# A change to a kernel

A Trainium2 kernel in raw Bass. Each change is traced through the code before it is run; then its result is given, and at the end why.

## The inputs

From the reference program:

~~~python
D_MODEL = 1024
BATCH = 1
SEQ = 256
DEPTH = 2
CTX_LEN = 256
GRID_W = 64
N_DIR = 2
N_BRANCH = 3
BRANCH_WIDTH = 512
RMS_EPS = 1e-6
NEG_INF = -1e30
RWKV_HEAD = 64
RWKV_HEADS = BRANCH_WIDTH // RWKV_HEAD
RWKV_DECAY_LORA = 64
RWKV_A_LORA = 64
RWKV_V_LORA = 32
RWKV_G_LORA = 128
RWKV_LNX_EPS = 64e-5
NA_HEAD = 64
NA_HEADS = BRANCH_WIDTH // NA_HEAD
NA_WIN_R = 8
NA_WIN_C = 16
NA_QC = 16
NA_BAND = NA_QC + NA_WIN_C
NA_NCB = GRID_W // NA_QC
MLSTM_HEADS = 4
MLSTM_DQK = 64
MLSTM_DV = BRANCH_WIDTH // MLSTM_HEADS
MLSTM_CHUNK = 64
GATE_CAP = 15.0
ROPE_ROT = MLSTM_DQK // 4
ROPE_BASE = 10000.0
N_EXPERTS = 64
TOP_K = 8
N_GROUPS = 8
TOPK_GROUPS = 4
D_EXPERT = 128
D_SHARED = 256
ROUTED_SCALE = 2.5
RWKV_COLS = 3 * BRANCH_WIDTH + N_DIR * RWKV_DECAY_LORA + N_DIR * RWKV_A_LORA + RWKV_G_LORA
NA_COLS = 3 * BRANCH_WIDTH
MLSTM_QK = MLSTM_HEADS * MLSTM_DQK
MLSTM_COLS = 2 * MLSTM_QK + 2 * BRANCH_WIDTH + 2 * N_DIR * MLSTM_HEADS
GATE_COLS = N_BRANCH * D_MODEL
~~~

The reference program's inputs, by name, type and shape:

~~~text
x: float32 [1, 256, 1024]
c: float32 [1, 1024]
ctx: float32 [1, 256, 1024]
c_ctx: float32 [1024]
w_ada: float32 [2, 1024, 6144]
b_ada: float32 [2, 6144]
norm1_g: float32 [2, 1024]
norm2_g: float32 [2, 1024]
w_in: float32 [2, 1024, 8080]
rw_mu: float32 [2, 1920]
rw_w0: float32 [2, 2, 512]
rw_w2: float32 [2, 2, 64, 512]
rw_a0: float32 [2, 2, 512]
rw_a2: float32 [2, 2, 64, 512]
rw_k_k: float32 [2, 512]
rw_k_a: float32 [2, 512]
rw_r_k: float32 [2, 8, 64]
rw_g2: float32 [2, 128, 512]
rw_lnx_g: float32 [2, 512]
rw_lnx_b: float32 [2, 512]
rw_v0: float32 [1, 512]
rw_v1: float32 [1, 512, 32]
rw_v2: float32 [1, 32, 512]
na_qn_g: float32 [2, 64]
na_kn_g: float32 [2, 64]
na_rpb: float32 [2, 8, 15, 31]
ml_i_bias: float32 [2, 2, 4]
ml_f_bias: float32 [2, 2, 4]
ml_norm_g: float32 [2, 512]
w_branch: float32 [2, 3, 512, 1024]
w_out: float32 [2, 1024, 1024]
moe_router: float32 [2, 1024, 64]
moe_bias: float32 [2, 64]
moe_w_gate: float32 [2, 64, 1024, 128]
moe_w_up: float32 [2, 64, 1024, 128]
moe_w_down: float32 [2, 64, 128, 1024]
sh_w_gate: float32 [2, 1024, 256]
sh_w_up: float32 [2, 1024, 256]
sh_w_down: float32 [2, 256, 1024]
~~~

## The kernel

This version passes the check below. Parts that the changes do not touch are left out, as marked.

~~~python
from contextlib import ExitStack
import numpy as np
import concourse.bass as bass
from concourse import mybir
F32 = mybir.dt.float32
U32 = mybir.dt.uint32
ALU = mybir.AluOpType
ACT = mybir.ActivationFunctionType
AX = mybir.AxisListType
P = 128
D = 1024
KD = D // P
SEQ = 256
CTX = 256
T = CTX + SEQ
DEPTH = 2
# ... lines 17 to 26 left out
E_ROUTED = 64
E_ALL = E_ROUTED + 2
TOP_K = 8
# ... lines 30 to 32 left out
SLOTS = 128
HALF = SLOTS // 2
HEAVY = (32, 8)
ROWS_AHEAD = (6, 7)
RING = 8
# ... lines 38 to 49 left out
    at = 0
# ... lines 51 to 59 left out
    at = 0
# ... lines 61 to 72 left out
        at, n = CST[name]
# ... lines 74 to 76 left out
    half = np.arange(P) // HD
# ... lines 78 to 106 left out
    row = np.arange(P)[:, None]
# ... lines 108 to 118 left out
    def __init__(self, sem, base=0):
        self.sem = sem
        self.base = base
    def at(self, n):
        return self.base + n
# ... lines 124 to 126 left out
    def __init__(self, nc):
        self.nc, self.free, self.used, self.count = nc, [], [], 0
    def signals(self, *names, fresh=False):
        out = []
        for n in names:
            self.count += 1
            if fresh or not self.free:
                s = Signal(self.nc.alloc_semaphore(f"{n}_{self.count}"))
            else:
                s = self.free.pop(0)
            if not fresh:
                self.used.append(s)
            out.append(s)
        return out
# ... lines 141 to 143 left out
    def cst(self, name, rows=P):
        at, n = CST[name]
        return self.cst_sb[0:rows, at:at + n]
    def par(self, l, name, rows=P):
        at, n = PAR[name]
# ... lines 149 to 154 left out
    at, g = {2: (1, "n1"), 3: (1, "n1"), 8: (4, "n2"), 9: (4, "n2")}[b]
    for s in range(2):
        last = dve.scalar_tensor_tensor(
            out=k.mod[:, l, s, b * 4:(b + 1) * 4], in0=k.mod[:, l, s, b * 4:(b + 1) * 4], scalar=1.0,
            in1=k.par(l, g)[:, b * 4 - at * KD:(b + 1) * 4 - at * KD], op0=ALU.add, op1=ALU.mult)
# ... lines 160 to 162 left out
AHEAD = tuple(sum(p) for p in PLAN)
# ... lines 164 to 177 left out
        last = pe.matmul(out, k.gate_ring[:, v % k.slots, c], h[:, c], start=c == 0, stop=c == KD - 1)
# ... lines 179 to 191 left out
def stage_start(nc, k, x, h, pr):
# ... lines 193 to 198 left out
    with ExitStack() as ctx:
        tmp = ctx.enter_context(nc.sbuf_tensor("start_tmp", [P, KD, T], F32))
        rstd = ctx.enter_context(nc.sbuf_tensor("start_rstd", [P, T], F32))
        ring = ctx.enter_context(nc.sbuf_tensor("ada_ring", [P, 2, KD, 512], F32))
        cv = ctx.enter_context(nc.sbuf_tensor("cv", [P, KD, 2], F32))
        sg = ctx.enter_context(nc.sbuf_tensor("cv_sig", [P, KD, 2], F32))
        row = ctx.enter_context(nc.sbuf_tensor("mod_row", [P, 2, P], F32))
        psS = ctx.enter_context(nc.psum_tensor("start_ps", [P, 512], F32))
        ps = ctx.enter_context(nc.psum_tensor("mod_ps", [P, 2, 512], F32))
        psT = ctx.enter_context(nc.psum_tensor("modT_ps", [P, ADA_FIRST, 512], F32))
        blocks = [pr[:, 0:8].rearrange("p a t -> p (a t)").rearrange("p (k n) -> p k n", k=KD),
                  pr[:, 8:16].rearrange("p a t -> p (a t)").rearrange("p (k n) -> p k n", k=KD), ring[:, 0], ring[:, 1]]
        with nc.Block(no_gpsimd_drain=True) as block:
            @block.sync
            def _(sp):
                sp.dma_start(cv[:], k.d_c).then_inc(cst_in.sem, 16)
                sp.dma_start(k.cst_sb[:], k.d_cst).then_inc(cst_in.sem, 16)
                sp.dma_start(k.par_sb[:], k.d_par).then_inc(cst_in.sem, 16)
                for i in range(2):
                    sp.dma_start(x[:, 4 * i:4 * i + 4], k.d_xin[:, 4 * i:4 * i + 4]).then_inc(x_in[i].sem, 16)
                for j in range(ADA_FIRST):
                    sp.dma_start(blocks[j], k.d_ada[0, j].rearrange("p (k n) -> p k n", k=KD)).then_inc(ada_in[j].sem, 16)
                load_projection(sp, k, 0, 0)
                load_projection(sp, k, 0, 1)
            @block.scalar
            def _(act):
# ... lines 225 to 238 left out
                for c in range(KD):
                    act.activation(h[:, c, 0:CTX], tmp[:, c, 0:CTX], ACT.Identity, scale=k.mod[:, 0, 0, KD + c:KD + c + 1],
                                   bias=k.mod[:, 0, 0, c:c + 1])
# ... lines 242 to 252 left out
                    pe.transpose(psT[:, j, 0:P], row[:, j % 2], k.cst("ident")).then_inc(turned.sem, 1)
# ... lines 254 to 285 left out
        for s, n in zip((cst_in, x_in0, x_in1, silu, zeroed, block_done, row_out, turned, ready, sq_done, sum_done, root_done,
                         scaled),
                        (48, 16, 16, 2, 1, ADA_FIRST, ADA_FIRST, ADA_FIRST, 1, KD, 1, 1, KD)):
# ... lines 289 to 302 stand in the diff
                if s * CTX >= t0:
                    cols = slice(s * CTX, (s + 1) * CTX)
                    yield (h[:, c, cols], tmp[:, c, cols], k.mod[:, l, s, 4 * KD + c:4 * KD + c + 1],
                           k.mod[:, l, s, 3 * KD + c:3 * KD + c + 1])
# ... lines 307 to 313 stand in the diff
                    act.activation(tmp[:, c, t0:T], x[:, c, t0:T], ACT.Square).then_inc(sq_done.sem, 1)
                act.wait_ge(sum_done.sem, sum_done.at(1))
                act.activation(rstd[:, t0:T], ps[:, 0:N], ACT.Ln, scale=1.0 / D, bias=k.cst("eps")[:, 0:1]
                               ).then_inc(logged.sem, 1)
                act.wait_ge(logged.sem, logged.at(1))
                act.activation(rstd[:, t0:T], rstd[:, t0:T], ACT.Exp, scale=-0.5).then_inc(root_done.sem, 1)
# ... lines 320 to 348 stand in the diff
    ada = ADA_BLOCKS if l == 0 else []
# ... lines 350 to 356 left out
    win_in, ada_in, ring = k.win_in, (ada0, ada1, ada2), k.win_ring
    with ExitStack() as ctx:
        ps = ctx.enter_context(nc.psum_tensor(f"win_ps{l}", [P, NB, 512], F32))
        psA = ctx.enter_context(nc.psum_tensor(f"win_psA{l}", [P, 512], F32))
        psT = ctx.enter_context(nc.psum_tensor(f"win_psT{l}", [P, 512], F32))
        if NA:
            aring = ctx.enter_context(nc.sbuf_tensor("ada_ring2", [P, 3, KD, 512], F32))
            row = ctx.enter_context(nc.sbuf_tensor("mod_row2", [P, 2, P], F32))
# ... lines 365 to 403 left out
                    pe.transpose(psT[:, 0:P], row[:, a % 2], k.cst("ident")).then_inc(ada_turned.sem, 1)
# ... lines 405 to 516 left out
    win_in, ring = k.win_in, k.win_ring
    late = {R_T + c for c in range(KC)} | {GD_T} | {16 + t for t in (*range(NQ_T, NQ_T + 4), MQ_T, MQ_T + 1, *range(MO_T, MO_T + 4))}
    def first(n):
        return CTX if n in late else 0
# ... lines 521 to 529 left out
    first_of, pair_of, ends, bank = [], [], [], 0
# ... lines 531 to 541 left out
        def sb(name, shape):
            return ctx.enter_context(nc.sbuf_tensor(f"win_{name}{l}", shape, F32))
        ps = ctx.enter_context(nc.psum_tensor(f"win_ps{l}", [P, NB, 512], F32))
# ... lines 545 to 548 left out
        tmp = sb("tmp", [P, 2, 3, 256])
# ... lines 550 to 575 left out
            def _(sp):
                sp.dma_start(k.d_h, h[:]).then_inc(h_saved.sem, 16)
                for j in range(2, NBLK):
                    sp.wait_ge(done.sem, done.at(block_end[j - 2]))
                    load_projection(sp, k, l, j)
                sp.wait_ge(h_saved.sem, h_saved.at(16))
# ... lines 582 to 613 left out
            def _(act):
                for u, (pair, j, m) in enumerate(units):
                    q, n = first_of[u], 4 * j + m
                    act.wait_ge(done.sem, done.at(q + 1))
                    if pair:
                        if pair_of[u] >= 2:
                            act.wait_ge(taken.sem, taken.at(pair_of[u] - 1))
                        act.activation(p1[:, pair_of[u] % 2], ps[:, q % NB, 0:256], ACT.Copy).then_inc(act_out.sem, 1)
                    else:
                        act.activation((pr if n < 16 else pn)[:, n % 16, first(n):T], ps[:, q % NB, first(n):T], ACT.Copy
                                       ).then_inc(act_out.sem, 1)
# ... lines 625 to 696 left out
    FIRST = 2
# ... lines 698 to 701 left out
        def sb(name, shape):
            return ctx.enter_context(nc.sbuf_tensor(f"na_{name}{l}", shape, F32))
        bias = sb("bias", [P, HEADS, 2, SEQ])
# ... lines 705 to 717 left out
        psS = ctx.enter_context(nc.psum_tensor(f"na_psS{l}", [P, 4, 512], F32))
        psT = ctx.enter_context(nc.psum_tensor(f"na_psT{l}", [P, 2, 4, P], F32))
# ... lines 720 to 727 left out
            def _(sp):
                for v in range(min(NF, FIRST)):
                    load_gate(sp, k, l, v)
                sp.dma_start(bias[:], k.d_nab[l].rearrange("p (h q n) -> p h q n", h=HEADS, q=2)
                             ).then_inc(bias_in.sem, 16)
                for v in range(FIRST, NF):
                    load_gate(sp, k, l, v)
                if NF:
                    for i, (a, b) in enumerate(((0, NF - 1), (NF - 1, NF))):
                        sp.wait_ge(k.ahead_out.sem, k.ahead_out.at(b))
                        sp.dma_start(k.d_gates[:, k.first_unit + a:k.first_unit + b, c0:T], k.gates[:, a:b]
                                     ).then_inc(saved.sem, 16)
                        sp.wait_ge(saved.sem, saved.at(16 * i + 16))
# ... lines 741 to 924 left out
        def sb(name, shape):
            return ctx.enter_context(nc.sbuf_tensor(f"ml_{name}{l}", shape, F32))
# ... lines 927 to 953 left out
        psT = pp("psT", [P, 2, 512])
        tri = mc[:, 0:2 * P].rearrange("p (d n) -> p d n", d=2)
        sel = mc[0:8, 2 * P:].rearrange("p (r n) -> p r n", r=8)
# ... lines 957 to 973 left out
            def _(sp):
                for v in range(k.slots):
                    load_gate(sp, k, l, v)
                sp.dma_start(mc[:], k.d_mlc).then_inc(cst_in.sem, 16)
                for v in range(k.slots, NF):
                    load_gate(sp, k, l, v)
                sp.wait_ge(k.ahead_out.sem, k.ahead_out.at(HEAD + MID))
                sp.dma_start(k.d_gates[:, u0:u0 + HEAD + MID, c0:T], k.gates[:, 0:HEAD + MID]).then_inc(saved.sem, 16)
                sp.wait_ge(saved.sem, saved.at(16))
                sp.wait_ge(k.ahead_out.sem, k.ahead_out.at(NF))
                sp.dma_start(k.d_gates[:, u0 + HEAD + MID:u0 + NF, c0:T], k.gates[:, HEAD + MID:NF]).then_inc(saved.sem, 16)
                sp.wait_ge(saved.sem, saved.at(32))
            @block.gpsimd
            def _(pool):
                for d in range(2):
                    pool.memset(w[:, d], 0.0)
                pool.memset(vml[:, :, :, P:MV], 1.0).then_inc(zeroed.sem, 1)
# ... lines 991 to 1231 left out
    FIRST = VS
# ... lines 1233 to 1241 left out
        def sb(name, shape):
            return ctx.enter_context(nc.sbuf_tensor(f"rf_{name}{l}", shape, F32))
# ... lines 1244 to 1254 left out
        ps = ctx.enter_context(nc.psum_tensor(f"rf_ps{l}", [P, 4, 512], F32))
# ... lines 1256 to 1333 left out
            def _(pool):
                for c in range(KC):
                    pool.wait_ge(shifted.sem, shifted.at(KS + c + 1))
                    pool.tensor_scalar(ka[:, c], pr[:, K_T + c], k.par(l, "ka")[:, c:c + 1], None, ALU.mult)
                    pool.wait_ge(kk_raw.sem, kk_raw.at(c + 1))
                    pool.tensor_scalar(pr[:, K_T + c], pr[:, K_T + c], oka[:, c:c + 1], None, ALU.mult
                                       ).then_inc(ka_done.sem, 1)
# ... lines 1341 to 1459 left out
    sem = [dict(zip(names, k.signals(*[f"scan{d}_{n}" for n in names]))) for d in range(2)]
# ... lines 1461 to 1466 left out
        def sb(name, shape):
            return [ctx.enter_context(nc.sbuf_tensor(f"sc_{name}{l}{d}", shape, F32)) for d in range(2)]
# ... lines 1469 to 1479 left out
        M = [[room[:, b, d] for d in range(2)] for b in range(2)]
# ... lines 1481 to 1487 left out
        ps = [ctx.enter_context(nc.psum_tensor(f"sc_ps{l}{d}", [P, 4, 512], F32)) for d in range(2)]
# ... lines 1489 to 1498 left out
        psU = [half(d, 2, 0) for d in range(2)]
        psS = [half(d, 2, 1) for d in range(2)]
# ... lines 1501 to 1733 left out
                    last.then_inc(sem[d]["turned"].sem, 1)
# ... lines 1735 to 1794 left out
    (y_sum, mean_ps, cen, sq_done, var_ps, logged, root_done, bon_ps, bon_out, scaled, affine, out_done, h_in) = k.signals(
        "ro_ysum", "ro_mean", "ro_centred", "ro_sq", "ro_var", "ro_log", "ro_root", "ro_bonus", "ro_bonus_out", "ro_scaled",
        "ro_affine", "ro_out", "ro_h_in")
    t0 = 0 if l == 0 else CTX
    N = T - t0
    with ExitStack() as ctx:
        def sb(name, n):
            return ctx.enter_context(nc.sbuf_tensor(f"ro_{name}{l}", [P, n, N], F32))
# ... lines 1803 to 1810 left out
            def _(sp):
                sp.dma_start(h[:, :, t0:T], k.d_h[:, :, t0:T]).then_inc(h_in.sem, 16)
                for v in range(NF):
                    load_gate(sp, k, l, v)
# ... lines 1815 to 1881 left out
def stage_merge(nc, k, l, pr, pn, x, h, late_gates, t0, x_source):
    N = T - t0
    (bw0, bw1, gw0, gw1, wo_in, x_in, g_done, g_out, y_done, y_out, merged, o_done, x_done, ahead_in0, ahead_in1) = k.signals(
        "mg_b_in0", "mg_b_in1", "mg_g_in0", "mg_g_in1", "mg_wo_in", "mg_x_in", "mg_gate", "mg_gate_out", "mg_y",
        "mg_y_out", "mg_merged", "mg_o", "mg_x", "mg_ahead_in0", "mg_ahead_in1")
# ... lines 1887 to 1892 left out
    with ExitStack() as ctx:
        ring = ctx.enter_context(nc.sbuf_tensor(f"mg_ring{l}", [P, 2, NG + NB, P], F32))
# ... lines 1895 to 1899 left out
        psY = ctx.enter_context(nc.psum_tensor(f"mg_psY{l}", [P, 3, 512], F32))
# ... lines 1901 to 2005 left out
def expert_units(l):
# ... lines 2007 to 2009 left out
    for u in range(n):
        pair = (u + 1) * pairs // n > u * pairs // n
# ... lines 2012 to 2018 stand in the diff
    NH, NP, NU, UNITS = expert_units(l)
# ... lines 2020 to 2041 stand in the diff
        y = sb("y", [P, OUT, D])
# ... lines 2043 to 2048 left out
        number = sb("number", [P, N])
# ... lines 2050 to 2054 left out
        oh = sb("oh", [P, NE])
        sc = sb("sc", [P, NTT, NE])
# ... lines 2057 to 2059 left out
        best = sb("best", [P, NTT, 8])
        rep = sb("rep", [P, NTT, GROUPS])
# ... lines 2062 to 2074 stand in the diff
        sw = ring[:, RING - 2:RING]
        spare = ring[:, RING - 4:RING - 2].rearrange("p s c n -> p (s c n)")[:, KD * T:]
        eq = spare[:, 0:NTT * 4 * NE].rearrange("p (t j e) -> p t j e", t=NTT, j=4)
        gt = spare[:, NTT * 4 * NE:NTT * 4 * NE + NE]
# ... lines 2079 to 2094 stand in the diff
        psH = bank[:, 2:4].rearrange("p q (c n) -> p q c n", n=P)
        psKey, psOrder = bank[:, 2, 0:NE], bank[0:1, 2, NE:2 * NE + 4]
        psCount = bank[:, 3, 0:NTT * NE].rearrange("p (t e) -> p t e", e=NE)
        psNext = (psG[:, 0, 3 * P:3 * P + NU], psG[:, 1, 3 * P:3 * P + NH])
        psU = (psG, psY)
# ... lines 2100 to 2103 left out
        def rows_free(r, u):
            return r * NU + (AHEAD if u < AHEAD else u + 1)
        def out_free(r, u):
            return r * (NU // OUT * 16) + u // OUT * 16 + 16
# ... lines 2108 to 2113 stand in the diff
            def loops(eng):
# ... lines 2115 to 2123 stand in the diff
                    sp.wait_ge(ht_moved.sem, ht_moved.at(16 * (tt + 1)))
                sp.wait_ge(order_out.sem, order_out.at(1))
                R = loops(sp)
                sp.wait_ge(rows_clear.sem, 1)
# ... lines 2128 to 2142 left out
            def _(pool):
                pool.memset(k.scratch[:, 0:1], 0.0).then_inc(y_done.sem, NU)
                pool.memset(k.scratch[:, 1:2], 0.0).then_inc(turned.sem, AHEAD)
                pool.memset(k.scratch[:, 2:3], 0.0).then_inc(out0.sem, 1)
# ... lines 2147 to 2155 stand in the diff
                    pool.indirect_dma_start(xg[:, u % AHEAD], None, k.d_ht[0:N],
                                            bass.IndirectOffsetOnAxis(ap=tok[:, column(u)], axis=0),
                                            bounds_check=N - 1, oob_is_err=False).then_inc(g_in[u % AHEAD].sem, 16)
# ... lines 2159 to 2178 left out
            def list_products(pe, low, high, done):
                pe.matmul(low[0:HALF], lists[0:NE], oh[0:NE, 0:NU], start=True, stop=True)
                pe.matmul(low[HALF:P, NH:NU], lists[0:NE], oh[0:NE, NU:NU + NP], start=True, stop=True)
# ... lines 2182 to 2194 stand in the diff
                        for c in range(4):
# ... lines 2196 to 2201 stand in the diff
                        last = pe.matmul(psM[s * NE:(s + 1) * NE, tt * P:(tt + 1) * P], pick[:, tt], k.cst("ident"),
                                         start=True, stop=True)
                last.then_inc(mask_ps.sem, 1)
# ... lines 2205 to 2237 stand in the diff
                pe.wait_ge(order_out.sem, order_out.at(1))
# ... lines 2239 to 2247 left out
                with pe.Fori(0, R) as r:
# ... lines 2249 to 2273 left out
                        pe.transpose(psG[:, u % 2, 2 * P:3 * P], a[:, u % 2], k.cst("ident")).then_inc(flipped.sem, 1)
# ... lines 2275 to 2287 left out
                    for u in range(NU):
# ... lines 2289 to 2298 left out
                        if u == NEXT_PE:
                            list_products(pe, *psNext, next_ps.sem)
                    flip(NU - 1)
                    down(NU - 1)
# ... lines 2303 to 2309 stand in the diff
                        if tt >= 2:
                            act.wait_ge(ht_moved.sem, ht_moved.at(16 * (tt - 1)))
                        act.activation(ht[:, tt % 2, q * 4:q * 4 + 4], psH[:, q], ACT.Copy).then_inc(ht_out.sem, 1)
# ... lines 2313 to 2343 left out
            def _(dve):
                def windowed(part):
                    if part == 0:
                        dve.scalar_tensor_tensor(out=window[:], in0=rank[:], scalar=lo[:], in1=number[:],
                                                 op0=ALU.is_gt, op1=ALU.mult)
                        dve.drain()
                    else:
                        dve.scalar_tensor_tensor(out=window[:], in0=rank[:], scalar=hi[:], in1=window[:],
                                                 op0=ALU.is_le, op1=ALU.mult)
                        dve.drain()
# ... lines 2354 to 2360 left out
                def targets(out, low, high):
# ... lines 2362 to 2377 stand in the diff
                dve.drain()
# ... lines 2379 to 2417 left out
                dve.tensor_scalar(key[:], rank[:, N - 1:N], float(NE), k.cst("ecol"), ALU.mult, ALU.subtract)
                dve.drain()
# ... lines 2420 to 2429 stand in the diff
                dve.tensor_reduce(pos[:], gt, AX.X, ALU.add)
                dve.drain()
                dve.tensor_scalar(oh[:], col[:], pos[:], None, ALU.is_equal).then_inc(ordered.sem, 1)
# ... lines 2433 to 2435 left out
                dve.tensor_scalar(lo[:], far[:], FAR, k.cst("upper")[:, 1:2], ALU.mult, ALU.add)
# ... lines 2437 to 2445 stand in the diff
                dve.tensor_scalar(cmax[:, 3:4], psOrder[:, NE:NE + 1], float(HEAVY[l]), None, ALU.is_gt)
# ... lines 2447 to 2450 left out
                dve.drain()
# ... lines 2452 to 2457 stand in the diff
                dve.wait_ge(list_ps.sem, list_ps.at(1))
                targets(dst, psLow, psHigh)
# ... lines 2460 to 2497 left out
                with dve.Fori(0, R) as r:
# ... lines 2499 to 2535 left out
                    for j in range(OUT):
# ... lines 2537 to 2546 stand in the diff
    NTT = N // P
    SL, PER = 8, 2
    NG = TOP_K // PER
# ... lines 2550 to 2554 left out
    diag_done, summed, mixed, turned, x_done, out_done = k.signals(
        "cb_diag", "cb_summed", "cb_mixed", "cb_turned", "cb_x", "cb_out")
    sq_done, sum_done, root_done, scaled, h_done, x_saved = k.signals(
# ... lines 2558 to 2561 left out
    with ExitStack() as ctx:
# ... lines 2563 to 2565 left out
        if norm:
# ... lines 2567 to 2569 left out
            tmp = ctx.enter_context(nc.sbuf_tensor(f"cn_tmp{l}", [P, 2, KD, P], F32))
            rstd = ctx.enter_context(nc.sbuf_tensor(f"cn_rstd{l}", [P, 2, P], F32))
# ... lines 2572 to 2574 left out
        ps = ctx.enter_context(nc.psum_tensor(f"cb_ps{l}", [P, 2, KD, P], F32))
        d_y = k.d_y.rearrange("(t p g j) n -> t g p j n", p=P, g=NG, j=PER)
        with nc.Block(no_gpsimd_drain=True) as block:
# ... lines 2578 to 2597 left out
            if norm:
                @block.scalar
                def _(act):
# ... lines 2601 to 2603 left out
                    def root(tt):
# ... lines 2605 to 2607 left out
                        act.activation(rstd[:, tt % 2], psN[:, tt % 2, 0:P], ACT.Sqrt, scale=1.0 / D,
                                       bias=k.cst("eps")[:, 0:1]).then_inc(root_done.sem, 1)
                    def modulate(tt, end):
                        act.wait_ge(scaled.sem, scaled.at(tt + 1))
                        s = tt * P // CTX
                        for c in range(end):
                            last = act.activation(h[:, c, tt * P:(tt + 1) * P], tmp[:, tt % 2, c], ACT.Identity,
                                                  scale=k.mod[:, l + 1, s, KD + c:KD + c + 1],
# ... lines 2616 to 2657 left out
                        dve.tensor_scalar(diag[:, tt * NP + i], k.cst("ident"), gj[:, n:n + 1], None, ALU.mult
                                          ).then_inc(diag_done.sem, 1)
# ... lines 2660 to 2724 left out
def hybrid_backbone_kernel(nc, d):
# ... lines 2726 to 2728 left out
    k.d_rt, k.d_moe, k.d_out = d["rt"], d["moe"], d["out"]
# ... lines 2730 to 2733 left out
    k.d_ht = nc.dram_tensor("h_rows", (T, D), F32).ap()
    k.d_y = nc.dram_tensor("y_rows", (T * TOP_K, D), F32).ap()
    with ExitStack() as top:
        def keep(name, shape, dt=F32):
# ... lines 2738 to 2740 left out
        k.mod = keep("mod", [P, DEPTH, 2, 6 * KD])
        k.scratch = keep("scratch", [P, 8])
        k.silu = keep("cv_silu", [P, KD, 2])
# ... lines 2744 to 2750 stand in the diff
        for l in range(DEPTH):
            t0 = 0 if l < DEPTH - 1 else CTX
            with ExitStack() as lay:
                pr = lay.enter_context(nc.sbuf_tensor(f"pr{l}", [P, 16, T], F32))
                h = lay.enter_context(nc.sbuf_tensor(f"h1_{l}", [P, KD, T], F32))
                with ExitStack() as mix:
                    vna = mix.enter_context(nc.sbuf_tensor(f"vna{l}", [P, 4, C], F32))
                    vml = mix.enter_context(nc.sbuf_tensor(f"vml{l}", [P, 4, ML_HEADS, MV], F32))
                    with nc.sbuf_tensor(f"win_ring{l}", [P, 2, KD, 512], F32) as win_ring:
# ... lines 2760 to 2772 left out
                with ExitStack() as rw:
# ... lines 2774 to 2784 left out
                    stage_rwkv_readout(nc, k, l, pr, kk, g, sg, h, late_gates)
# ... lines 2786 to 2798 stand in the diff
def layout(i):
# ... lines 2800 to 2803 left out
    def wt(w, cols=None):
# ... lines 2805 to 2843 left out
    row, col = t // GRID_W, t % GRID_W
# ... lines 2845 to 2851 left out
    rt = np.concatenate([a["moe_router"].reshape(DEPTH, KD, P, E_ROUTED).transpose(0, 2, 1, 3).reshape(DEPTH, P, -1),
# ... lines 2853 to 2876 left out
~~~

## The check

Each version is built for the chip and then run in the instruction-level simulator with its race detector on. The run must end, and the outputs must be finite and agree with the reference within bounds. A version can fail by a data race, a semaphore race, a deadlock, NaN or inf, wrong values, a read of memory that it has not written, or a refusal by the build. The simulator fills memory that was never written with NaN and refuses most reads of bytes that still belong to an earlier tile.

## Change 1, to the kernel above

~~~diff
--- before.py
+++ after.py
@@ -289,14 +289,38 @@
             s.advance(n)
         for s in ada_in:
             s.advance(16)
-def stage_norm(nc, k, l, x, h, t0, wr):
-    sq_done, pair_done, sum_done, logged, root_done, scaled, h_done = k.signals(
-        "norm_sq", "norm_pair", "norm_sum", "norm_log", "norm_root", "norm_scaled", "norm_h")
+class Routing:
+    def __init__(self, nc, ctx, l):
+        def sb(name, shape):
+            return ctx.enter_context(nc.sbuf_tensor(f"rt_{name}{l}", shape, F32))
+        self.wr = sb("wr", [P, KD + 1, E_ROUTED])
+        self.xt = sb("xt", [P, 2, KD, SLOTS])
+        self.tri = sb("tri", [E_ROUTED, 2, E_ROUTED])
+        self.col = sb("col", [P, E_ROUTED])
+        self.eid = sb("eid", [E_ROUTED, 1])
+        self.psT = ctx.enter_context(nc.psum_tensor(f"xp_psT{l}", [P, 2, KD, SLOTS], F32))
+        spread = self.xt[:].rearrange("p s c n -> p (s c n)")
+        self.bank = self.psT[:].rearrange("p s (q c) n -> p (s q) (c n)", q=2)
+        N = T - (0 if l < DEPTH - 1 else CTX)
+        self.one, self.mT, self.base = (spread[:, j * T:j * T + N] for j in range(3))
+        self.segments = [j for j in range(2) if j * CTX >= T - N]
+        self.halves = [slice(j * E_ROUTED, (j + 1) * E_ROUTED) for j in range(len(self.segments))]
+        self.rest = spread[:, 3 * T:]
+def stage_norm(nc, k, l, x, h, t0, rt, xg, sw):
+    sq_done, pair_done, sum_done, logged, root_done, scaled = k.signals(
+        "norm_sq", "norm_pair", "norm_sum", "norm_log", "norm_root", "norm_scaled")
+    clear, cleared, weighted, biased, scored, score_scaled = k.signals(
+        "rt_clear", "rt_cleared", "rt_weighted", "rt_biased", "rt_scores_ps", "rt_scaled")
     N = T - t0
+    segments, halves = rt.segments, rt.halves
+    M = len(segments) * E_ROUTED
+    psScore, psBias = rt.bank[:, 1, 0:N], rt.bank[:, 0, 0:1]
     BY_DVE = 2
     with ExitStack() as ctx:
         tmp = ctx.enter_context(nc.sbuf_tensor(f"norm_tmp{l}", [P, KD, T], F32))
         rstd = ctx.enter_context(nc.sbuf_tensor(f"norm_rstd{l}", [P, T], F32))
+        wrs = ctx.enter_context(nc.sbuf_tensor(f"rt_wrs{l}", [P, KD, M], F32))
+        bias = ctx.enter_context(nc.sbuf_tensor(f"rt_bias{l}", [P, 1], F32))
         ps = ctx.enter_context(nc.psum_tensor(f"norm_ps{l}", [P, 512], F32))
         def parts(c):
             for s in range(2):
@@ -307,7 +331,12 @@
         with nc.Block(no_gpsimd_drain=True) as block:
             @block.sync
             def _(sp):
-                sp.dma_start(wr[:], k.d_rt[l].rearrange("p (c n) -> p c n", n=E_ROUTED)).then_inc(k.wr_in.sem, 16)
+                sp.dma_start(rt.wr[:], k.d_rt[l].rearrange("p (c n) -> p c n", n=E_ROUTED)).then_inc(k.wr_in.sem, 16)
+                sp.dma_start(sw, k.d_moe[l, E_ROUTED:E_ALL].rearrange("a p (c n) -> p a c n", n=P)
+                             ).then_inc(k.sw_in.sem, 16)
+                sp.wait_ge(clear.sem, clear.at(1))
+                sp.dma_start(xg[:, 1:], xg[:, 0:1].broadcast_to([P, ROWS_AHEAD[l] - 1, D])).then_inc(cleared.sem, 16)
+                sp.wait_ge(cleared.sem, cleared.at(16))
             @block.scalar
             def _(act):
                 for c in range(KD):
@@ -320,29 +349,71 @@
                 for c in range(KD - BY_DVE):
                     act.wait_ge(scaled.sem, scaled.at(c + 1))
                     for out, src, scale, shift in parts(c):
-                        last = act.activation(out, src, ACT.Identity, scale=scale, bias=shift)
-                    last.then_inc(h_done.sem, 1)
+                        act.activation(out, src, ACT.Identity, scale=scale, bias=shift)
+                act.wait_ge(score_scaled.sem, score_scaled.at(len(segments)))
+                for j, half in enumerate(halves):
+                    score = rt.mT[half, j * CTX:(j + 1) * CTX]
+                    act.activation(score, score, ACT.Sigmoid, bias=bias[half])
+            @block.gpsimd
+            def _(pool):
+                pool.memset(xg[:, 0], 0.0).then_inc(clear.sem, 1)
+                pool.wait_ge(k.wr_in.sem, k.wr_in.at(16))
+                for half, seg in zip(halves, segments):
+                    pool.tensor_tensor(wrs[:, :, half], rt.wr[:, 0:KD],
+                                       k.mod[:, l, seg, 4 * KD:5 * KD].unsqueeze(2).broadcast_to([P, KD, E_ROUTED]),
+                                       ALU.mult).then_inc(weighted.sem, 1)
             @block.vector
             def _(dve):
                 for c in range(0, KD, 2):
                     dve.wait_ge(sq_done.sem, sq_done.at(c + 2))
-                    dve.tensor_tensor(tmp[:, c, t0:T], tmp[:, c, t0:T], tmp[:, c + 1, t0:T], ALU.add
-                                      ).then_inc(pair_done.sem, 1)
+                    dve.tensor_tensor(tmp[:, c, t0:T], tmp[:, c, t0:T], tmp[:, c + 1, t0:T], ALU.add)
+                    if c % 4 == 2:
+                        dve.drain()
+                        dve.tensor_tensor(tmp[:, c - 2, t0:T], tmp[:, c - 2, t0:T], tmp[:, c, t0:T], ALU.add
+                                          ).then_inc(pair_done.sem, 1)
+                NE, EMPTY = E_ROUTED, float(N * TOP_K)
+                dve.memset(rt.one, 1.0)
+                dve.tensor_scalar(rt.eid[:], k.cst("ecol", NE), float(NE - 1), None, ALU.add)
+                dve.drain()
+                dve.tensor_tensor_scan(rt.base, rt.one, rt.one, 0.0, ALU.mult, ALU.add)
+                dve.drain()
+                dve.tensor_scalar(rt.col[:], rt.base[:, 0:NE], -1.0, None, ALU.add)
+                dve.drain()
+                for s in range(2):
+                    dve.tensor_scalar(rt.tri[:, s], rt.col[0:NE], rt.eid[:], None, ALU.is_gt)
+                dve.tensor_scalar(rt.base, rt.base, -float(TOP_K), EMPTY + TOP_K, ALU.mult, ALU.add)
+                dve.wait_ge(biased.sem, biased.at(1))
+                dve.tensor_copy(bias[0:M], psBias[0:M])
                 dve.wait_ge(root_done.sem, root_done.at(1))
                 for c in range(KD):
                     dve.tensor_tensor(tmp[:, c, t0:T], x[:, c, t0:T], rstd[:, t0:T], ALU.mult).then_inc(scaled.sem, 1)
                 dve.drain()
                 for c in range(KD - BY_DVE, KD):
                     for out, src, scale, shift in parts(c):
-                        last = dve.tensor_scalar(out, src, scale, shift, ALU.mult, ALU.add)
-                    last.then_inc(h_done.sem, 1)
+                        dve.tensor_scalar(out, src, scale, shift, ALU.mult, ALU.add)
+                dve.wait_ge(scored.sem, scored.at(1))
+                for j, half in enumerate(halves):
+                    cols = slice(j * CTX, (j + 1) * CTX)
+                    dve.tensor_tensor(rt.mT[half, cols], psScore[half, cols], rstd[half, t0 + j * CTX:t0 + (j + 1) * CTX],
+                                      ALU.mult).then_inc(score_scaled.sem, 1)
             @block.tensor
             def _(pe):
-                for c in range(0, KD, 2):
-                    pe.wait_ge(pair_done.sem, pair_done.at(c // 2 + 1))
-                    last = pe.matmul(ps[:, 0:N], k.cst("ones"), tmp[:, c, t0:T], start=c == 0, stop=c == KD - 2)
+                pe.wait_ge(k.wr_in.sem, k.wr_in.at(16))
+                for half, seg in zip(halves, segments):
+                    for c in range(KD):
+                        last = pe.matmul(psBias[half], rt.wr[:, c], k.mod[:, l, seg, 3 * KD + c:3 * KD + c + 1],
+                                         start=c == 0, stop=c == KD - 1)
+                last.then_inc(biased.sem, 1)
+                for c in range(0, KD, 4):
+                    pe.wait_ge(pair_done.sem, pair_done.at(c // 4 + 1))
+                    last = pe.matmul(ps[:, 0:N], k.cst("ones"), tmp[:, c, t0:T], start=c == 0, stop=c == KD - 4)
                 last.then_inc(sum_done.sem, 1)
-        for s, n in zip((sq_done, pair_done, sum_done, logged, root_done, scaled, h_done), (KD, KD // 2, 1, 1, 1, KD, KD)):
+                pe.wait_ge(weighted.sem, weighted.at(len(segments)))
+                for c in range(KD):
+                    last = pe.matmul(psScore[0:M], wrs[:, c], x[:, c, t0:T], start=c == 0, stop=c == KD - 1)
+                last.then_inc(scored.sem, 1)
+        for s, n in zip((sq_done, pair_done, sum_done, logged, root_done, scaled, clear, cleared, weighted, biased, scored,
+                         score_scaled), (KD, 2, 1, 1, 1, KD, 1, 16, len(segments), 1, 1, len(segments))):
             s.advance(n)
 def stage_projection(nc, k, l, h, pr, pn, vna, vml):
     NBLK, NB = 10, 6
@@ -2012,7 +2083,7 @@
         units.append((pair, sum(x[0] == pair for x in units), e))
         e += 1 + pair
     return heavy, pairs, n, units
-def stage_moe(nc, k, l, x, t0, gj, ring, h, wr):
+def stage_moe(nc, k, l, x, t0, gj, ring, h, rt, xg):
     N = T - t0
     NTT = N // P
     NE, GS = E_ROUTED, E_ROUTED // GROUPS
@@ -2020,22 +2091,21 @@
     AHEAD = ROWS_AHEAD[l]
     EMPTY = float(N * TOP_K)
     user = [u for u, (pair, n, e) in enumerate(UNITS) for s in range(1 + pair)]
-    (sw_in, scored, score_out, picked, mask_ps, mask_out, rank_ps, keyed, key_ps, ordered, order_ps, order_out,
+    (scored, score_out, picked, mask_ps, mask_out, rank_ps, keyed, key_ps, ordered, order_ps, order_out,
      ht_ps, ht_out, ht_moved, gu_done, sig_done, act_done, d_done, x_done, listed, list_ps, count_ps, gj_done) = k.signals(
-        "sh_w_in", "rt_scores_ps", "rt_scores", "rt_picked", "rt_mask_ps", "rt_mask", "rt_nth_ps", "rt_keys",
+        "rt_scores_ps", "rt_scores", "rt_picked", "rt_mask_ps", "rt_mask", "rt_nth_ps", "rt_keys",
         "rt_keys_ps", "rt_ordered", "rt_order_ps", "rt_order", "ht_ps", "ht_out", "ht_moved", "sh_gu", "sh_sig", "sh_act",
         "sh_down", "sh_x", "rt_listed", "rt_list_ps", "rt_count_ps", "rt_gj")
     loop = k.signals(*[f"xp_w{j}" for j in range(RING)], *[f"xp_g{j}" for j in range(AHEAD)],
                      *[f"xp_st{j}" for j in range(OUT)], fresh=True)
     w_in, g_in, stored = loop[0:RING], loop[RING:RING + AHEAD], loop[RING + AHEAD:]
-    (table, rows_clear, waited, turned, xt_out, xg_done, xs_done, xa_done, flipped, flip_out, y_done, out0, out1, next_list,
-     next_ps, next_out) = k.signals("xp_table", "xp_clear", "xp_waited", "xp_turned", "xp_xt", "xp_gu", "xp_sig", "xp_act", "xp_flip",
+    (table, ht_late, rows_clear, waited, turned, xt_out, xg_done, xs_done, xa_done, flipped, flip_out, y_done, out0, out1, next_list,
+     next_ps, next_out) = k.signals("xp_table", "ht_late", "xp_clear", "xp_waited", "xp_turned", "xp_xt", "xp_gu", "xp_sig", "xp_act", "xp_flip",
                           "xp_flip_out", "xp_y", "xp_out0", "xp_out1", "xp_next", "xp_next_ps", "xp_next_out", fresh=True)
     with ExitStack() as ctx:
         def sb(name, shape, dt=F32):
             return ctx.enter_context(nc.sbuf_tensor(f"rt_{name}{l}", shape, dt))
-        xg = sb("xg", [P, AHEAD, D])
-        xt = sb("xt", [P, 2, KD, SLOTS])
+        xt, tri, col, eid, wr = rt.xt, rt.tri, rt.col, rt.eid, rt.wr
         sg = sb("sg", [P, 2, P])
         a = sb("a", [P, 2, P])
         aT = sb("aT", [P, 2, SLOTS])
@@ -2062,13 +2132,10 @@
         msk = sb("msk", [P, NTT, GROUPS])
         neg = sb("neg", [P, NTT, GROUPS])
         tot = sb("tot", [P, NTT])
-        tri = sb("tri", [NE, 2, NE])
-        col = sb("col", [P, NE])
         dg = sb("dg", [NE, NE])
         key = sb("key", [P, 1])
         pos = sb("pos", [P, 1])
         far = sb("far", [P, 1])
-        eid = sb("eid", [NE, 1])
         over = sb("over", [NE, 4])
         cmax = sb("cmax", [1, 8])
         unused = sb("unused", [1, OUT, 16])
@@ -2079,16 +2146,14 @@
         ht = y[:, 0:2].rearrange("p s (c n) -> p s c n", n=P)
         sgs = y[:, 2].rearrange("p (j n) -> p j n", j=2)
         acts = y[:, 3].rearrange("p (j n) -> p j n", j=2)
-        spread = xt[:].rearrange("p s c n -> p (s c n)")
-        one, mT, base = (spread[:, j * T:j * T + N] for j in range(3))
-        sel = spread[:, 3 * T:3 * T + NTT * NE].rearrange("p (t e) -> p t e", e=NE)
-        cut = spread[:, 3 * T + NTT * NE:3 * T + 2 * NTT * NE].rearrange("p (t e) -> p t e", e=NE)
+        one, mT, base = rt.one, rt.mT, rt.base
+        sel = rt.rest[:, 0:NTT * NE].rearrange("p (t e) -> p t e", e=NE)
+        cut = rt.rest[:, NTT * NE:2 * NTT * NE].rearrange("p (t e) -> p t e", e=NE)
         top = a[:].rearrange("p s n -> p (s n)")[:, 0:NTT * GROUPS * 8].rearrange("p (t q j) -> p t q j", q=GROUPS, j=8)
-        psT = ctx.enter_context(nc.psum_tensor(f"xp_psT{l}", [P, 2, KD, SLOTS], F32))
+        psT, bank = rt.psT, rt.bank
         psG = ctx.enter_context(nc.psum_tensor(f"xp_psG{l}", [P, 2, 512], F32))
         psY = ctx.enter_context(nc.psum_tensor(f"xp_psY{l}", [P, 2, 512], F32))
-        bank = psT[:].rearrange("p s (q c) n -> p (s q) (c n)", q=2)
-        psS = bank[:, 0, 0:NTT * NE].rearrange("p (t e) -> p t e", e=NE)
+        psS = [bank[:, j, 0:2 * NE].rearrange("p (t e) -> p t e", e=NE) for j in range(NTT // 2)]
         psNth = bank[:, 0, 0:N]
         psM = bank[:, 1, 0:N]
         psLow, psHigh = bank[:, 1, 0:NU], bank[:, 0, 0:NH]
@@ -2108,6 +2173,7 @@
         def column(u):
             pair, n, e = UNITS[u]
             return slice(NH + n, NH + n + 1) if pair else slice(n, n + 1)
+        FIRST, LISTS = (5, 3) if l == 0 else (6, 14)
         NEXT_AT = 2
         NEXT_PE = 16
         with nc.Block(no_gpsimd_drain=True) as block:
@@ -2115,9 +2181,7 @@
                 return eng.value_load(passes[0:1, 0:1], min_val=1, max_val=T // SLOTS)
             @block.sync
             def _(sp):
-                sp.dma_start(sw, k.d_moe[l, E_ROUTED:E_ALL].rearrange("a p (c n) -> p a c n", n=P)
-                             ).then_inc(sw_in.sem, 16)
-                for tt in range(NTT):
+                for tt in range(2):
                     sp.wait_ge(ht_out.sem, ht_out.at(2 * (tt + 1)))
                     sp.dma_start(k.d_ht[tt * P:(tt + 1) * P], ht[:, tt % 2].rearrange("p c n -> p (c n)")
                                  ).then_inc(ht_moved.sem, 16)
@@ -2147,9 +2211,14 @@
                 pool.memset(k.scratch[:, 3:4], 0.0).then_inc(out1.sem, 1)
                 for j in range(OUT):
                     pool.dma_start(unused[:, j], k.d_par[0:1, 0:16]).then_inc(stored[j].sem, 16)
-                pool.memset(xg[:], 0.0).then_inc(rows_clear.sem, 1)
-                pool.wait_ge(rows_clear.sem, 1)
-                pool.wait_ge(ht_moved.sem, ht_moved.at(16 * NTT))
+                pool.memset(k.scratch[:, 5:6], 0.0).then_inc(rows_clear.sem, 1)
+                for tt in range(2, NTT):
+                    pool.wait_ge(ht_out.sem, ht_out.at(2 * (tt + 1)))
+                    pool.dma_start(k.d_ht[tt * P:(tt + 1) * P], ht[:, tt % 2].rearrange("p c n -> p (c n)")
+                                   ).then_inc(ht_late.sem, 16)
+                if NTT > 2:
+                    pool.wait_ge(ht_late.sem, 16 * (NTT - 2))
+                pool.wait_ge(ht_moved.sem, ht_moved.at(32))
                 def gather(r, u):
                     pool.wait_ge(turned.sem, rows_free(r, u))
                     pool.sem_inc(waited.sem, 1)
@@ -2182,13 +2251,12 @@
                 pe.matmul(high[HALF:P], lists[NE:P], oh[NE:P, 0:NH], start=True, stop=True).then_inc(done, 1)
             @block.tensor
             def _(pe):
-                pe.wait_ge(k.wr_in.sem, k.wr_in.at(16))
                 for tt in range(NTT):
-                    for c in range(KD):
-                        last = pe.matmul(psS[:, tt], h[:, c, t0 + tt * P:t0 + (tt + 1) * P], wr[:, c],
-                                         start=c == 0, stop=c == KD - 1)
+                    half = rt.halves[tt * P // CTX]
+                    last = pe.transpose(psS[tt * P // CTX][:, tt % 2], rt.mT[half, tt * P:(tt + 1) * P],
+                                        k.cst("ident")[half, half])
                 last.then_inc(scored.sem, 1)
-                for tt in range(NTT):
+                def turn_h(tt):
                     for q in range(2):
                         if tt:
                             pe.wait_ge(ht_out.sem, ht_out.at(2 * tt - 1 + q))
@@ -2196,6 +2264,13 @@
                             last = pe.transpose(psH[:, q, c], h[:, q * 4 + c, t0 + tt * P:t0 + (tt + 1) * P],
                                                 k.cst("ident"))
                         last.then_inc(ht_ps.sem, 1)
+                def shared_in(j, q, c):
+                    return pe.matmul(psU[j][:, q, 0:N], sw[:, j, q * KD + c], h[:, c, t0:T], start=c == 0, stop=c == KD - 1)
+                turn_h(0)
+                turn_h(1)
+                pe.wait_ge(k.sw_in.sem, k.sw_in.at(16))
+                for c in range(FIRST):
+                    shared_in(0, 0, c)
                 pe.wait_ge(picked.sem, picked.at(1))
                 for tt in range(NTT):
                     for s in range(2):
@@ -2205,33 +2280,36 @@
                 pe.wait_ge(mask_out.sem, mask_out.at(1))
                 pe.matmul(psNth, tri[:].rearrange("p s e -> p (s e)"), mT[0:NE], start=True, stop=True
                           ).then_inc(rank_ps.sem, 1)
+                pe.wait_ge(ht_out.sem, ht_out.at(4))
+                pe.wait_ge(keyed.sem, keyed.at(1))
+                pe.matmul(psKey, k.cst("ones", NE), dg[:], start=True, stop=True).then_inc(key_ps.sem, 1)
+                shared_in(0, 0, FIRST)
+                pe.wait_ge(ordered.sem, ordered.at(1))
+                pe.matmul(psOrder[:, 0:NE], eid[:], oh[0:NE], start=True, stop=True)
+                pe.matmul(psOrder[:, NE:NE + 4], k.cst("ones", NE)[:, 0:1], over[:], start=True, stop=True
+                          ).then_inc(order_ps.sem, 1)
+                for c in range(FIRST + 1, KD):
+                    shared_in(0, 0, c)
+                pe.wait_ge(order_out.sem, order_out.at(1))
+                for tt in range(2, NTT):
+                    turn_h(tt)
+                    for c in range(4 * (tt - 2), 4 * (tt - 1)):
+                        last = shared_in(0, 1, c)
+                for c in range(4 * (NTT - 2), KD):
+                    last = shared_in(0, 1, c)
+                last.then_inc(gu_done.sem, 1)
                 pe.wait_ge(ht_out.sem, ht_out.at(2 * NTT))
                 for tt in range(NTT):
                     last = pe.matmul(psCount[:, tt], mT[0:NE, tt * P:(tt + 1) * P], tri[:, 0], start=True, stop=True)
                 last.then_inc(count_ps.sem, 1)
-                pe.wait_ge(sw_in.sem, sw_in.at(16))
-                def shared_in(j, q, c):
-                    return pe.matmul(psU[j][:, q, 0:N], sw[:, j, q * KD + c], h[:, c, t0:T], start=c == 0, stop=c == KD - 1)
-                for c in range(4):
-                    shared_in(0, 0, c)
-                pe.wait_ge(keyed.sem, keyed.at(1))
-                pe.matmul(psKey, k.cst("ones", NE), dg[:], start=True, stop=True).then_inc(key_ps.sem, 1)
-                for c in range(4, KD if l else 6):
-                    shared_in(0, 0, c)
-                pe.wait_ge(ordered.sem, ordered.at(1))
-                pe.matmul(psOrder[:, 0:NE], eid[:], oh[0:NE], start=True, stop=True)
-                pe.matmul(psOrder[:, NE:NE + 4], k.cst("ones", NE)[:, 0:1], over[:], start=True, stop=True
-                          ).then_inc(order_ps.sem, 1)
-                for c in range(KD if l else 6, KD):
-                    shared_in(0, 0, c)
-                for c in range(KD):
-                    last = shared_in(0, 1, c)
-                last.then_inc(gu_done.sem, 1)
                 for c in range(KD):
                     shared_in(1, 0, c)
+                    if c == LISTS:
+                        pe.wait_ge(listed.sem, listed.at(1))
+                        list_products(pe, psLow, psHigh, list_ps.sem)
                 for c in range(KD):
                     last = shared_in(1, 1, c)
-                    if c == (0 if l == 0 else KD - 2):
+                    if c == LISTS - KD:
                         pe.wait_ge(listed.sem, listed.at(1))
                         list_products(pe, psLow, psHigh, list_ps.sem)
                 last.then_inc(gu_done.sem, 1)
@@ -2303,7 +2381,9 @@
             @block.scalar
             def _(act):
                 act.wait_ge(scored.sem, scored.at(1))
-                act.activation(sc[:], psS, ACT.Sigmoid).then_inc(score_out.sem, 1)
+                for j in range(NTT // 2):
+                    last = act.activation(sc[:, 2 * j:2 * j + 2], psS[j], ACT.Copy)
+                last.then_inc(score_out.sem, 1)
                 for tt in range(NTT):
                     for q in range(2):
                         act.wait_ge(ht_ps.sem, ht_ps.at(2 * tt + q + 1))
@@ -2362,16 +2442,6 @@
                     dve.tensor_scalar(out[0:HALF], low[0:HALF], -1.0, EMPTY, ALU.mult, ALU.add)
                     dve.tensor_scalar(out[HALF:P, NH:NU], low[HALF:P, NH:NU], -1.0, EMPTY, ALU.mult, ALU.add)
                     return dve.tensor_scalar(out[HALF:P, 0:NH], high[HALF:P], -1.0, EMPTY, ALU.mult, ALU.add)
-                dve.memset(one, 1.0)
-                dve.tensor_scalar(eid[:], k.cst("ecol", NE), float(NE - 1), None, ALU.add)
-                dve.drain()
-                dve.tensor_tensor_scan(base, one, one, 0.0, ALU.mult, ALU.add)
-                dve.drain()
-                dve.tensor_scalar(col[:], base[:, 0:NE], -1.0, None, ALU.add)
-                dve.drain()
-                for s in range(2):
-                    dve.tensor_scalar(tri[:, s], col[0:NE], eid[:], None, ALU.is_gt)
-                dve.tensor_scalar(base, base, -float(TOP_K), EMPTY + TOP_K, ALU.mult, ALU.add)
                 dve.wait_ge(score_out.sem, score_out.at(1))
                 for tt in range(NTT):
                     dve.tensor_tensor(sel[:, tt], sc[:, tt], wr[:, KD], ALU.add)
@@ -2420,10 +2490,6 @@
                 dve.tensor_scalar(dg[:], k.cst("ident", NE)[:, 0:NE], key[0:NE], None, ALU.mult).then_inc(keyed.sem, 1)
                 for j, most in enumerate((HALF, SLOTS, 2 * SLOTS, 3 * SLOTS)):
                     dve.tensor_scalar(over[:, j:j + 1], rank[0:NE, N - 1:N], float(most), None, ALU.is_gt)
-                dve.wait_ge(rank_ps.sem, rank_ps.at(1))
-                dve.tensor_tensor(number[:], base, psNth, ALU.subtract)
-                dve.drain()
-                dve.tensor_tensor(number[:], number[:], mT, ALU.mult)
                 dve.wait_ge(key_ps.sem, key_ps.at(1))
                 dve.tensor_scalar(gt, psKey, key[:], None, ALU.is_gt)
                 dve.drain()
@@ -2437,9 +2503,6 @@
                 dve.tensor_scalar(inc[:], inc[:], float(HALF), None, ALU.add)
                 dve.drain()
                 dve.tensor_scalar(hi[:], lo[:], float(HALF), None, ALU.add)
-                dve.drain()
-                windowed(0)
-                windowed(1)
                 dve.wait_ge(order_ps.sem, order_ps.at(1))
                 dve.tensor_copy(perm[:], psOrder[:, 0:NE])
                 dve.tensor_scalar(cmax[:, 0:3], psOrder[:, NE + 1:NE + 4], 0.0, None, ALU.is_gt)
@@ -2452,6 +2515,13 @@
                 dve.tensor_scalar(cmax[:, 6:7], cmax[:, 5:6], 1.0, None, ALU.add)
                 dve.drain()
                 dve.tensor_copy(passes[:], cmax[:, 6:7]).then_inc(order_out.sem, 1)
+                dve.wait_ge(rank_ps.sem, rank_ps.at(1))
+                dve.tensor_tensor(number[:], base, psNth, ALU.subtract)
+                dve.drain()
+                dve.tensor_tensor(number[:], number[:], mT, ALU.mult)
+                dve.drain()
+                windowed(0)
+                windowed(1)
                 for j in range(HALF // 8):
                     last = eight(j)
                 last.then_inc(listed.sem, 1)
@@ -2537,10 +2607,10 @@
                         dve.wait_ge(stored[j].sem, (r + 1) * (NU // OUT * 16) + 16)
                     dve.tensor_copy(dst[:], nxt[:])
                     dve.tensor_scalar(tok[:], nxt[:], 3, None, ALU.logical_shift_right).then_inc(table.sem, 1)
-        for s, n in zip((k.wr_in, sw_in, scored, score_out, picked, mask_ps, mask_out, rank_ps, keyed, key_ps, ordered,
+        for s, n in zip((k.wr_in, k.sw_in, scored, score_out, picked, mask_ps, mask_out, rank_ps, keyed, key_ps, ordered,
                          order_ps, order_out, ht_ps, ht_out, ht_moved, gu_done, sig_done, act_done, d_done, x_done, listed,
                          list_ps, count_ps, gj_done),
-                        (16, 16) + (1,) * 11 + (2 * NTT, 2 * NTT, 16 * NTT, 2, 2, 2, KD, KD, 1, 1, 1, 1)):
+                        (16, 16) + (1,) * 11 + (2 * NTT, 2 * NTT, 32, 2, 2, 2, KD, KD, 1, 1, 1, 1)):
             s.advance(n)
 def stage_combine(nc, k, l, x, t0, gj, h=None, pr=None):
     N = T - t0
@@ -2744,7 +2814,7 @@
         k.win_in = k.signals("win_in0", "win_in1", fresh=True)
         k.ahead_in = k.signals(*[f"ahead_in{j}" for j in range(4)], fresh=True)
         k.ahead_done, k.ahead_out = k.signals("ahead_done", "ahead_out", fresh=True)
-        (k.wr_in,) = k.signals("rt_w_in", fresh=True)
+        k.wr_in, k.sw_in = k.signals("rt_w_in", "sh_w_in", fresh=True)
         pn = keep("pn", [P, 16, T])
         x = pn[:, NK_T:NK_T + KD]
         gj = [keep(f"gj{l}", [P, (T if l < DEPTH - 1 else CTX) // P * TOP_K]) for l in range(DEPTH)]
@@ -2786,13 +2856,15 @@
                     k.end_stage()
                 stage_merge(nc, k, l, pr, pn, x, h, late_gates, t0, k.d_x if l else k.d_xin)
                 k.end_stage()
-            with nc.sbuf_tensor(f"rt_wr{l}", [P, KD + 1, E_ROUTED], F32) as wr, \
-                    nc.sbuf_tensor(f"moe_ring{l}", [P, RING, 3 * KD, P], F32) as ring:
+            with ExitStack() as ffn:
+                rt = Routing(nc, ffn, l)
+                ring = ffn.enter_context(nc.sbuf_tensor(f"moe_ring{l}", [P, RING, 3 * KD, P], F32))
+                xg = ffn.enter_context(nc.sbuf_tensor(f"rt_xg{l}", [P, ROWS_AHEAD[l], D], F32))
                 h = ring[:, RING - 4:RING - 2].rearrange("p s c n -> p (s c n)")[:, 0:KD * T].rearrange(
                     "p (c t) -> p c t", c=KD)
-                stage_norm(nc, k, l, x, h, t0, wr)
+                stage_norm(nc, k, l, x, h, t0, rt, xg, ring[:, RING - 2:RING])
                 k.end_stage()
-                stage_moe(nc, k, l, x, t0, gj[l], ring, h, wr)
+                stage_moe(nc, k, l, x, t0, gj[l], ring, h, rt, xg)
                 k.end_stage()
         stage_combine(nc, k, DEPTH - 1, x, CTX, gj[DEPTH - 1])
         k.end_stage()
~~~

### Trace

1. Hunks in order.
- `Routing`: owns wr, xt, tri, col, eid and the four PSUM banks of psT, and cuts `one`, `mT`, `base`, `rest` from xt.
- `stage_norm`: loads sw, clears xg, folds squares in fours, builds the rank constants, and computes router scores from x with weights times modulation.
- `stage_moe` signals: `sw_in` leaves and `ht_late` enters. `psS` becomes one view per segment.
- SP moves two h row tiles and Pool moves the rest.
- PE is reordered: score transposes, two `turn_h`, keys, order, remaining `turn_h`, psCount, lists.
- ACT copies scores. On DVE, `number` and `windowed` now follow `order_out`.
- Advance counts change, `k.sw_in` is added, and the caller allocates `rt`, ring and xg.

2. Shapes in `Routing`. `spread` has 2·8·128 = 2048 columns, with `one` at 0, `mT` at 512, `base` at 1024 and `rest` from 1536. For l=0, sel and cut take 2·4·64 = 512, an exact fit. `segments` is [0,1] for l=0. For l=1, T−N = 256 leaves [1], and `halves` is [0:64]. The `bank` rearrangement gives four banks of 512.

3. Squares. c=0 gives tmp0+=tmp1. c=2 gives tmp2+=tmp3, a drain, then tmp0+=tmp2 with the first `pair_done`. c=6 gives the second. PE takes c=0 and 4, waits for 1 and 2, and stops at c == 4. DVE rewrites tmp only after `root_done`, which follows `sum_done`. The count of 2 agrees.

4. Is the score formula right? h = x·rstd·mod[4KD+c] + mod[3KD+c]. `wrs` carries the 4KD factor, `psBias` sums wr times the 3KD column, and rstd multiplies the product. For l=0, rows 64:128 use segment 1 and only columns 256:512 are kept. For l=1, j=0 takes psScore columns 0:256 and rstd columns 256:512, which match x from t0. The sigmoid adds `bias[half]`. Algebraically it equals the former product, with only rounding changed.

5. Ordering in the norm. Pool and PE both wait for `wr_in`. `wrs` is signalled by `weighted`, and PE waits for len(segments). psBias is in bank 0 and is read by DVE after `biased`, while psScore is in bank 1 and the norm sum in its own bank. The bias copy precedes a drain and the `score_scaled` increments that ACT waits for. No cycle appears: PE's bias work needs only wr, and DVE passes `biased` before `root_done`. Pool touches no PSUM, and its operands are [P,8,64] with a stride-0 last dimension.

6. xg clearing. Pool zeroes slot 0 and increments `clear`. SP waits, copies to slots 1..5 (1..6 for l=1), then waits for 16. The source repeats, which a DMA source may, and each destination element is named once. Gathers start a stage later, so the rows skipped by bounds in the first gather into each slot hold zeros. The new scratch memset preserves the `rows_clear` wait of SP.

7. Space. In stage_moe the same tensors exist as before. In the norm for l=1 the temporaries are 16384+2048+4096+4 = 22532 bytes. Moe replaces them with y, at least 16384, then sg, a and aT at 3072, number, rank and window at about 3072, and further tensors such as oh and sc, so its sum is no smaller. The norm stage fits where moe did. PSUM holds 5 banks in the norm and 8 in moe.

8. Score transposes. tt=0,1 read rows 0:64 into bank 0. tt=2,3 read rows 64:128 with `ident[64:128, 64:128]` into bank 1. The Trainium skill's page "PSUM — Partial Sum Buffer" warns that different row tiles in one bank and quadrant collide, and the two-entry `psS` keeps them in separate banks. mT was written for exactly these halves and columns. psM overwrites bank 1 only after `picked`, which follows ACT's `score_out`. psNth overwrites bank 0 later still.

9. psH against psKey and psOrder. Both use bank 2. PE waits for `ht_out.at(4)`, so tiles 0 and 1 have been evacuated before psKey. `ordered` follows the psKey reads and `order_out` follows the psOrder reads. PE waits for `order_out` before `turn_h(2)`. psCount in bank 3 waits for `ht_out` at 2·NTT.

10. Can the delayed `turn_h(2)` deadlock? ACT runs its whole ht loop in order, so after tile 1 it waits for `ht_ps` 5, which needs `order_out`, hence `mask_out`. If ACT produced `mask_out` after that loop, this would be a cycle. The producer is in left-out lines. The printed old PE code waits for `mask_out` and later separately for `ht_out.at(2 * NTT)`, which would be redundant if ACT copied the mask after the loop. That points to DVE, though it does not prove it. With DVE the chain is picked, mask, keyed, ordered, order_out, with no need of tile 2.

11. Row moves. SP moves tiles 0 and 1, waiting after each at 16 and 32. ACT for tt=2 waits for 16 and for tt=3 waits for 32, so both ht slots are free. Pool waits for `ht_out` 6 and 8 and issues two DMAs on `ht_late`. No wait takes an intermediate value, and the only wait is for 32, the full sum. Pool then waits for `ht_moved` 32 before any gather, so d_ht is complete. For l=1 no late DMA exists and the wait is skipped. Expert output into y comes after gathers, so it cannot overwrite ht while Pool's DMAs read it.

12. Shared products, l=0: (0,0) runs c=0..4, then 5, then 6,7. (0,1) runs 0..3 after tile 2 and 4..7 after tile 3, and the tail range is empty with `last` bound. l=1: 0..5, 6, 7, then range(0,8). Each has one start and one stop, in its own bank. sw is waited for through `k.sw_in.at(16)`, and its base advances by 16 per layer.

13. Lists. For l=0 the products come after (1,0) c=3, and LISTS−KD = −5 never matches. For l=1, 14 misses the first loop and 6 hits in the second, so they run once. DVE reads psNth in bank 0 before `listed`, so psHigh may overwrite it. DVE's route to `listed` needs `order_ps` and `rank_ps`, both issued earlier by PE. The `hi` write has drains between it and `windowed`, and `number` is drained before use.

14. Counts. The signal tuples match their names, 23 and 17. The advance tuple is (16,16), eleven ones, 2NTT, 2NTT, 32 and the rest, in line with the increments. The constants tri, base and eid cross the stage end, as h does.

15. Weighing. No printed line gives a race, a stale read or an illegal operand. The riskiest new access is tile 2's transpose into bank 2, closed by PE's `order_out` wait. The remaining doubts are the unseen producer of `mask_out` (a deadlock if it is ACT) and changed rounding of router scores near a top-k tie. The forecast is a pass.

Verdict before the run: it passes the check (chance of passing: 80 in 100).

### Result

The version passed the check. It also gave the right result on a Trainium2 chip.

## Why change 1 passed

A near version failed with a data race:

~~~text
PsumBankConflict: PSUM bank conflict (core 0): PE WRITE(xp_psT0) and the earlier PE WRITE(xp_psT0) both use PSUM bank 0, partitions 0-31, and nothing orders them: the earlier instruction is PE instruction #4390 and engine PE is only synchronized with PE instructions through #4388. PSUM collision: two Tensor Engine matmuls from different row tiles (stationary operands at SBUF partitions 0 and 64, tiling mode 64x128) write the same PSUM bank quadrant (partitions 0-127 and 0-127) without ordering. The PE array runs different row tiles of one tiling mode concurrently; on trn2 this is NRT error 1004 (PSUM_COLLISION) at 4 or more fp32 columns per matmul and silently wrong sums at 1-2 columns.
[cut]
~~~

From that version to this one (the hunks that bear on the fault; 3 others are left out):

~~~diff
--- before.py
+++ after.py
@@ -2154,5 +2154,5 @@
         psG = ctx.enter_context(nc.psum_tensor(f"xp_psG{l}", [P, 2, 512], F32))
         psY = ctx.enter_context(nc.psum_tensor(f"xp_psY{l}", [P, 2, 512], F32))
-        psS = bank[:, 0, 0:NTT * NE].rearrange("p (t e) -> p t e", e=NE)
+        psS = [bank[:, j, 0:2 * NE].rearrange("p (t e) -> p t e", e=NE) for j in range(NTT // 2)]
         psNth = bank[:, 0, 0:N]
         psM = bank[:, 1, 0:N]
@@ -2252,5 +2254,6 @@
                 for tt in range(NTT):
                     half = rt.halves[tt * P // CTX]
-                    last = pe.transpose(psS[:, tt], rt.mT[half, tt * P:(tt + 1) * P], k.cst("ident")[half, half])
+                    last = pe.transpose(psS[tt * P // CTX][:, tt % 2], rt.mT[half, tt * P:(tt + 1) * P],
+                                        k.cst("ident")[half, half])
                 last.then_inc(scored.sem, 1)
                 def turn_h(tt):
@@ -2379,5 +2382,7 @@
             def _(act):
                 act.wait_ge(scored.sem, scored.at(1))
-                act.activation(sc[:], psS, ACT.Copy).then_inc(score_out.sem, 1)
+                for j in range(NTT // 2):
+                    last = act.activation(sc[:, 2 * j:2 * j + 2], psS[j], ACT.Copy)
+                last.then_inc(score_out.sem, 1)
                 for tt in range(NTT):
                     for q in range(2):
~~~

The place most exposed is the score transposes for l=0. `rt.mT[half, ...]` and `k.cst("ident")[half, half]` start at partition 0 for tt=0,1 and at partition 64 for tt=2,3, so PE uses two row tiles back to back with no wait between them. The rule is in the skill's PSUM page and in the message: different row tiles of one tiling mode must not write the same bank and quadrant unordered.

The near version had `psS = bank[:, 0, 0:NTT * NE]...` and wrote `psS[:, tt]`, so all four tiles landed in bank 0. Its message names PE against PE on `xp_psT0`, bank 0, stationary operands at partitions 0 and 64, tiling mode 64x128. The pair is likely a transpose from tt=0,1 and one from tt=2,3, since the message names no tt.

The passing version uses `bank[:, j, 0:2 * NE]` and `psS[tt * P // CTX][:, tt % 2]`: half 0 writes bank 0 and half 1 writes bank 1. ACT copies each bank separately and increments `score_out` after the last copy. Later writers of these banks stand behind `picked`. For l=1 there is only the half 0:64, hence one row tile.

The trace in hindsight. The forecast was right. Step 8 decided it: it named the row-tile rule and closed it with the two-entry `psS`, the very lines in which the near version differs. The last step ranked tile 2's transpose into bank 2 as riskier, though the near run broke at the score transposes.

Step 7 is false in "for l=1 are 16384+2048+4096+4 = 22532": `wrs` there is 8·64·4 = 2048 bytes, so the sum is 20484; 22532 belongs to l=0. The step's conclusion stands. Step 5 is loose in giving all of Pool's operands a stride-0 last dimension: only the `k.mod` operand, broadcast to `[P, KD, E_ROUTED]`, has it, while `rt.wr[:, 0:KD]` and `wrs[:, :, half]` step by one element. Nothing rests on that.

Step 10 rested on left-out lines for the producer of `mask_out`, and the pass settles that no deadlock arises. The rounding doubt of step 15 is settled for the inputs tested.

To carry over. When a change makes matmuls or transposes read operands from different starting partitions with fewer than 128 rows, list the bank and quadrants each row tile writes, and where different row tiles of one tiling mode write the same bank and quadrant, give each row tile its own bank or put a wait or an explicit drain between them.
